# A change to a kernel

A Trainium2 kernel in raw Bass. Each change is traced through the code before it is run; then its result is given, and at the end why.

## The inputs

From the reference program:

~~~python
D_MODEL = 1024
BATCH = 1
SEQ = 512
DEPTH = 1
CONV_WIDTH = D_MODEL
CONV_K = 3
HEAD_DIM = 64
N_Q_HEADS = 8
N_KV_HEADS = 2
GQA_GROUP = N_Q_HEADS // N_KV_HEADS
WINDOW = 128
BLOCK = WINDOW
ROPE_THETA = 10000.0
Q_WIDTH = N_Q_HEADS * HEAD_DIM
KV_WIDTH = N_KV_HEADS * HEAD_DIM
D_FF = 2816
FFN_CONV_K = 3
EPS = 1e-5
IN_SIZES = (CONV_WIDTH, CONV_WIDTH, CONV_WIDTH, Q_WIDTH, KV_WIDTH, KV_WIDTH, D_MODEL, D_MODEL)
IN_WIDTH = sum(IN_SIZES)
IN_SPLITS = tuple(int(c) for c in np.cumsum(IN_SIZES)[:-1])
N_SB_HEADS = 8
N_FOX_HEADS = 8
SB_WIDTH = N_SB_HEADS * HEAD_DIM
FOX_WIDTH = N_FOX_HEADS * HEAD_DIM
MIX_WIDTH = SB_WIDTH + FOX_WIDTH
IN_WIDTH_2 = 3 * SB_WIDTH + 3 * FOX_WIDTH + N_FOX_HEADS
BLOCK_Q = 128
N_MOD = 9
EPS_2 = 1e-6
_drawn_inputs = setup_inputs
def setup_inputs(seed=0):
    out = dict(first_inputs(seed))
    for name, value in second_inputs(seed + 1).items():
        if name != "x":
            out[name + "_2"] = value
    return out
def setup_inputs(seed=0):
    import zlib
    import numpy as np
    out = dict(_drawn_inputs(seed))
    spreads = {}
    factors = {'b_attn_out': 4.341,
     'sinks': 5.548,
     'norm_ffn_w': 3.777,
     'ffn_conv_b': 5.4,
     'b_mod_2': 3.639,
     'g_ffn1_2': 6.342,
     'g_mix_2': 4.565,
     'g_q_2': 8.0,
     'g_k_2': 8.0,
     'g_ffn2_2': 7.942}
    for name, (base, spread) in spreads.items():
        noise = np.random.default_rng([zlib.crc32(name.encode()), seed]).standard_normal(out[name].shape)
        drawn = base * np.exp(spread * noise) if base else spread * noise
        out[name] = jnp.asarray(drawn.astype(out[name].dtype))
    for name, factor in factors.items():
        out[name] = (out[name] * factor).astype(out[name].dtype)
    return out
~~~

## The kernel

This version passes the check below. Parts that the changes do not touch are left out, as marked.

~~~python
from contextlib import ExitStack
import numpy as np
import concourse.bass as bass
from concourse import mybir
from concourse.alu_op_type import AluOpType as ALU
ACT = mybir.ActivationFunctionType
F32 = mybir.dt.float32
F32R = mybir.dt.float32r
I32 = mybir.dt.int32
AX_X = mybir.AxisListType.X
P = 128
SEQ = 512
TB = SEQ // P
D_MODEL = 1024
KC = D_MODEL // P
HEAD_DIM = 64
D_FF = 2816
FF_TILES = D_FF // P
FF_PARTS = (8, 8, 6)
N_SWA_HEADS = 8
IN1 = dict(cb=0, cc=1024, cx=2048, q=3072, k=3584, v=3712, gc=3840, ga=4864)
IN2 = dict(sq=0, sk=512, sv=1024, fq=1536, fk=2048, fv=2560, ff=3072)
# ... lines 23 to 30 stand in the diff
ROPE_THETA = 10000.0
TWO_PI = 6.283185307179586
PI_A = 6.28125
# ... lines 34 to 41 stand in the diff
TRI_OFF = (0, 512, 896, 1152)
TRI_N = (512, 384, 256, 128)
TRI = 1280
PACKED = ((0, 0, 512), (1, 512, 384), (2, 896, 384))
SB_BANKS = ((2, 3, 4), (5, 6, 7))
SB_OUT = 2
# ... lines 48 to 51 left out
VEC_TILES = (
# ... lines 53 to 55 left out
    (("b_mod_2", N_MOD * KC),),
# ... lines 57 to 67 left out
UNITS = []
U = {}
def stage_units(name, strips):
    U[name] = len(UNITS)
    UNITS.extend(strips)
# ... lines 73 to 76 left out
stage_units("mix_out", [("w_mix_out", t * P, 0, KC) for t in range(KC)])
def ffn_units(name, a, a0, b, b0, down):
    t0 = 0
    for part, tiles in enumerate(FF_PARTS):
        stage_units((name, "up", part), [s for t in range(t0, t0 + tiles) for s in ((a, a0 + t * P, 0, KC), (b, b0 + t * P, 0, KC))])
        stage_units((name, "down", part), [(down, t * P, t0, tiles) for t in range(KC)])
# ... lines 83 to 90 left out
N_UNITS = len(UNITS)
# ... lines 92 to 112 left out
def f32(t):
    return t.bitcast(F32)
def two_blocks(nc, d, out):
    ctx = ExitStack()
    with ctx:
        def sb(name, shape, dt=F32, stack=ctx):
# ... lines 119 to 127 stand in the diff
        ident = consts[:, C_IDENT:C_IDENT + P]
        ident_r = sb("ident_r", [P, P], F32R)
        ones = sb("ones", [P, P])
        mask_win = sb("mask_win", [P, 2 * P], F32R)
        mask_first = sb("mask_first", [P, 2 * P], F32R)
        tri_neg = sb("tri_neg", [P, P], F32R)
# ... lines 134 to 138 left out
        mod = sb("mod", [P, MOD_TILES])
        gains = sb("gains", [P, 6 * KC])
        c_act = sb("c_act", [P, KC])
# ... lines 142 to 148 left out
        with ExitStack() as r1:
            fq, fk, fv, sv = (sb(n, [P, KC // 2, SEQ], F32, r1) for n in ("fq", "fk", "fv", "sv"))
        with ExitStack() as r1:
            y_hi = sb("y_hi", [P, KC, SEQ], F32R, r1)
            y_lo = sb("y_lo", [P, KC, SEQ], F32R, r1)
            ctx.push(r1.pop_all())
        with ExitStack() as r2:
# ... lines 156 to 163 stand in the diff
            nf_lo = sb("nf_lo", [N_FOX, SEQ], F32R, r2)
            f_hi = sb("f_hi", [P, 2, SEQ], F32R, r2)
            f_lo = sb("f_lo", [P, 2, SEQ], F32R, r2)
        with ExitStack() as r2:
            g_conv = sb("g_conv", [P, KC, SEQ], F32, r2)
            q1 = sb("q1", [P, KC // 2, SEQ], F32, r2)
            k1 = sb("k1", [P, 2, SEQ], F32, r2)
            v1 = sb("v1", [P, TB, P], F32, r2)
            ctx.push(r2.pop_all())
        with ExitStack() as r3:
            mod_acc = sb("mod_acc", [P, MOD_TILES, P], F32, r3)
        with ExitStack() as r3:
            o_hi = sb("o_hi", [P, KC // 2, SEQ], F32R, r3)
            o_lo = sb("o_lo", [P, KC // 2, SEQ], F32R, r3)
        with ExitStack() as r3:
# ... lines 179 to 182 left out
            k_hi = sb("k_hi", [P, SEQ], F32R, r3)
            k_lo = sb("k_lo", [P, SEQ], F32R, r3)
            att_a = sb("att_a", [P, TRI], F32, r3)
            att_b = sb("att_b", [P, TRI], F32, r3)
            p_hi = sb("p_hi", [P, TRI], F32R, r3)
            p_lo = sb("p_lo", [P, TRI], F32R, r3)
# ... lines 189 to 195 stand in the diff
            sem(n) for n in ("const_in", "x_landed", "vec_landed", "pos_landed", "row_landed"))
        x_turned, x_set, vec_turned, vec_set = (sem(n) for n in ("x_turned", "x_set", "vec_turned", "vec_set"))
        pool_set, const_set, tables_set = sem("pool_set"), sem("const_set"), sem("tables_set")
        angle_set, silu_c_set = sem("angle_set"), sem("silu_c_set")
        act_own, dve_own, pe_own = sem("act_own"), sem("dve_own"), sem("pe_own")
        squared, summed, total_done, rstd_set = (sem(n) for n in ("squared", "summed", "total_done", "rstd_set"))
        normed, u_hi_set, u_lo_set, x_updated = (sem(n) for n in ("normed", "u_hi_set", "u_lo_set", "x_updated"))
        hidden_set, y_hi_set, y_lo_set, hidden_act = (sem(n) for n in ("hidden_set", "y_hi_set", "y_lo_set", "hidden_act"))
        hidden_pre = sem("hidden_pre")
        rotated, roped, v_turned, v_set, k_copied, kv_set = (
            sem(n) for n in ("rotated", "roped", "v_turned", "v_set", "k_copied", "kv_set"))
        q_hi_set, q_lo_set, v_hi_set, v_lo_set = (sem(n) for n in ("q_hi_set", "q_lo_set", "v_hi_set", "v_lo_set"))
        w_scored, w_peak, w_exped, w_prob, w_turned, w_valued, w_out = (
            sem(n) for n in ("w_scored", "w_peak", "w_exped", "w_prob", "w_turned", "w_valued", "w_out"))
# ... lines 210 to 219 stand in the diff
        sb_scored, sb_soft, sb_kept, sb_masked, sb_later, sb_exped, sb_valued, sb_out = (
            sem(n) for n in ("sb_scored", "sb_soft", "sb_kept", "sb_masked", "sb_later", "sb_exped", "sb_valued", "sb_out"))
        head_sq, head_total, head_root, head_normed = (sem(n) for n in ("head_sq", "head_total", "head_root", "head_normed"))
        fx_f, fx_scored, fx_peak, fx_exped, fx_prob, fx_turned, fx_valued, fx_out = (
            sem(n) for n in ("fx_f", "fx_scored", "fx_peak", "fx_exped", "fx_prob", "fx_turned", "fx_valued", "fx_out"))
        out_turned, out_copied, out_written = sem("out_turned"), sem("out_copied"), sem("out_written")
# ... lines 226 to 231 left out
        def strip(u):
            name, c, k0, n_k = UNITS[u]
            w = d[name] if len(d[name].shape) == 2 else d[name][0]
            return w.rearrange("(k p) n -> p k n", p=P)[:, k0:k0 + n_k, c:c + P]
        def tri(banks, j):
            return ps[:, banks[TRI_BANK[j]], TRI_COL[j]:TRI_COL[j] + TRI_N[j]]
        def packed(banks):
            return [(banks[b], at, n) for b, at, n in PACKED]
        EPS_COL = {EPS1: small[:, 0:1], EPS2: small[:, 1:2]}
# ... lines 241 to 247 stand in the diff
        for _s, _name in enumerate(("ffn1", "mix2", "ffn2")):
            GAIN[_name] = lambda c, s=_s: gains[:, s * KC + c:s * KC + c + 1]
            SHIFT[_name] = lambda c, s=_s: mod[:, 3 * s * KC + c:3 * s * KC + c + 1]
        EPS_OF = {"mix": EPS1, "ffn0": EPS1, "final": EPS1, "ffn1": EPS2, "mix2": EPS2, "ffn2": EPS2}
        def factor(s, c):
            return gains[:, (3 + s) * KC + c:(3 + s) * KC + c + 1]
        MOD_CUTS = (0, 36, 48, 60, MOD_TILES)
        MOD_BANK = (6, 5, 4, 4)
        def sync(e):
            e.dma_start(consts[:, :], d["consts"]).then_inc(const_in, 16)
            x_tok = d["x"][0].rearrange("(t p) n -> p t n", p=P)
# ... lines 259 to 267 stand in the diff
                ins.then_inc(act_own, 1)
                own[0] += 1
                e.wait_ge(act_own, own[0])
            def cut_hi(u):
# ... lines 272 to 281 stand in the diff
                    ready(c)
                    if n0 + c >= 2:
                        e.wait_ge(summed, n0 + c - 1)
                    e.activation(t_b[c % 2][:, :], x[:, c, :], ACT.Square).then_inc(squared, 1)
            def root(which):
                e.preload_act_table_set(LN_EXP)
                e.wait_ge(total_done, SQ[which] + 1)
                after_own(e.activation(rstd[:, :], bank(AUX), ACT.Ln, bias=EPS_COL[EPS_OF[which]], scale=1.0 / D_MODEL))
                e.activation(rstd[:, :], rstd[:, :], ACT.Exp, scale=-0.5).then_inc(rstd_set, 1)
            def norm(which, first_unit):
                root(which)
                if first_unit:
                    e.wait_ge(unit_done, first_unit)
# ... lines 295 to 316 left out
            e.dma_start(pos32.bitcast(I32), d["positions"].broadcast_to([P, SEQ])).then_inc(pos_landed, 16)
            e.dma_start(sink_c[:, :], d["sinks"].broadcast_to([P, N_SWA_HEADS])).then_inc(row_landed, 16)
            e.dma_start(bf_c[:, :], d["b_f_2"].broadcast_to([P, N_FOX])).then_inc(row_landed, 16)
            for c in range(KC):
                e.wait_ge(x_turned, c + 1)
                e.activation(x[:, c, :], bank(2 + c % 4), ACT.Copy).then_inc(x_set, 1)
            squares("mix", lambda c: e.wait_ge(x_set, c + 1))
            e.wait_ge(vec_set, 3)
            e.activation(c_act[:, :], vec[:, VEC["c_2"]:VEC["c_2"] + KC], ACT.Silu).then_inc(silu_c_set, 1)
# ... lines 326 to 333 left out
            for c in range(6):
                u = U["qkv"] + c
                cut_hi(u + 2)
                e.wait_ge(unit_done, u + 1)
# ... lines 338 to 345 left out
            e.activation(v1[:, :, :], bank(6).rearrange("p (t n) -> p t n", n=P), ACT.Copy).then_inc(v_set, 1)
            for kv in range(2):
                e.wait_ge(k_copied, 2)
                e.activation(k1[:, kv, :], bank(2 + kv), ACT.Copy).then_inc(kv_set, 1)
            def stage_heads(n, q_src, k_src, v_src):
                for h in range(2):
                    rows = slice(HEAD_DIM * h, HEAD_DIM * (h + 1))
                    e.activation(q_hi[rows, h, :], q_src[rows, :], ACT.Copy, scale=SCALE).then_inc(q_hi_set, 1)
                e.activation(k_hi[:, :], k_src, ACT.Copy).then_inc(q_hi_set, 1)
                if v_src is not None:
                    stage_values(v_src)
            def stage_values(v_src):
                for h in range(2):
                    cols = slice(HEAD_DIM * h, HEAD_DIM * (h + 1))
                    e.activation(v_hi[:, :, h, cols], v_src(h), ACT.Copy).then_inc(v_hi_set, 1)
# ... lines 361 to 367 left out
            def win_cut(n):
                e.wait_ge(w_turned, n + 1)
                for b, at, w in ((4, 0, 512), (5, 512, 384)):
                    e.activation(p_hi[:, at:at + w], ps[:, b, 0:w], ACT.Copy).then_inc(p_hi_set, 1)
            e.wait_ge(row_landed, 32)
            for r in range(4):
                for j in range(2):
                    t = 2 * r + j
                    for s, sec in enumerate(("cc", "cx", "cb", "gc")):
# ... lines 377 to 389 left out
                        if step == 5:
                            e.wait_ge(w_valued, 2 * r + 2)
                            e.activation(q1[:, r, :], bank(O_BANK), ACT.Copy).then_inc(w_out, 1)
                        cut_hi(u + 2)
                        if sec == "cc":
                            e.wait_ge(unit_done, u + 1)
                            e.wait_ge(y_lo_set, max(0, t - 1))
                            e.activation(t_b[j][:, :], ubank(u), ACT.Identity, bias=vcol("b_in", IN1["cc"] // P + t)).then_inc(bank_read[u % 2], 1)
                        elif sec == "cb":
                            e.wait_ge(bank_read[u % 2], u // 2 + 1)
                            e.activation(y_hi[:, t, :], t_b[j][:, :], ACT.Copy).then_inc(y_hi_set, 1)
                        elif sec == "gc":
                            e.wait_ge(unit_done, u + 1)
                            e.activation(g_conv[:, t, :], ubank(u), ACT.Sigmoid, bias=vcol("b_in", IN1["gc"] // P + t)).then_inc(bank_read[u % 2], 1)
            for c in range(KC // 2):
# ... lines 405 to 407 left out
                e.activation(o_hi[:, c, :], q1[:, c, :], ACT.Copy).then_inc(o_hi_set, 1)
            for c in range(KC):
                cut_hi(U["conv_out"] + c + 2)
            for t in range(KC):
                u = U["merge"] + 2 * t
                cut_hi(u + 2)
                e.wait_ge(unit_done, u + 1)
                if t >= 2:
                    e.wait_ge(y_lo_set, Y_FILL["merge"] + t - 1)
                e.activation(t_b[t % 2][:, :], ubank(u), ACT.Sigmoid, bias=vcol("b_in", IN1["ga"] // P + t)).then_inc(bank_read[u % 2], 1)
                cut_hi(u + 3)
                e.wait_ge(hidden_set, t + 1)
                e.activation(y_hi[:, t, :], t_b[t % 2][:, :], ACT.Copy).then_inc(y_hi_set, 1)
            residual(U["mix_out"], "ffn0")
            def ffn(f, last=None):
                for part, tiles in enumerate(FF_PARTS):
                    u0 = U[f, "up", part]
                    y0 = Y_FILL[f, part]
                    for t in range(tiles):
                        j = t % 2
                        g = sum(FF_PARTS[:part]) + t
                        u = u0 + 2 * t
                        cut_hi(u + 2)
                        e.wait_ge(unit_done, u + 1)
# ... lines 432 to 442 stand in the diff
                            if t < 2:
                                e.wait_ge(u_lo_set, (FILL[f"ffn{f}"] + 1) * KC)
                            e.activation(t_b[j][:, :], ubank(u), ACT.Silu).then_inc(bank_read[u % 2], 1)
                        cut_hi(u + 3)
                        e.wait_ge(bank_read[(u + 1) % 2], (u + 1) // 2 + 1)
                        e.activation(y_hi[:, t, :], t_b[j][:, :], ACT.Copy).then_inc(y_hi_set, 1)
                    if part < 2:
                        residual(U[f, "down", part])
# ... lines 451 to 456 left out
            e.wait_ge(mod_set, 1)
# ... lines 458 to 464 left out
            e.wait_ge(unit_done, u + 1)
            e.wait_ge(u_lo_set, (FILL["mix2"] + 1) * KC)
            e.activation(t_b[0][:, :], ubank(u), ACT.Copy).then_inc(bank_read[u % 2], 1)
            e.preload_act_table_set(LN_EXP)
            e.wait_ge(f_sum, 1)
            after_own(e.activation(fe, fa, ACT.Abs))
            after_own(e.activation(fe, fe, ACT.Exp, scale=-1.0))
            e.activation(fe, fe, ACT.Ln, bias=1.0).then_inc(f_log, 1)
            def sb_soft_plus(m):
# ... lines 474 to 478 left out
                after_own(ins)
                after_own(e.activation(a[:, :], a[:, :], ACT.Exp, scale=-1.0))
# ... lines 481 to 486 left out
            def project_v(u, dst, n, between=None):
                e.wait_ge(unit_done, u + 1)
                if n:
                    e.wait_ge(pv_turned, n)
                e.activation(v_t, ubank(u), ACT.Copy).then_inc(proj_v, 1)
                e.wait_ge(pv_turned, n + 1)
                e.activation(dst, ubank(u), ACT.Copy).then_inc(bank_read[u % 2], 1)
            for t in range(4):
                u = U["proj_s"] + 3 * t
                cut_hi(u + 2)
                e.wait_ge(unit_done, u + 1)
                e.wait_ge(mod_set, 4)
                e.activation(sq[:, t, :], ubank(u), ACT.Copy).then_inc(bank_read[u % 2], 1)
# ... lines 500 to 503 left out
            e.activation(nf_hi[:, :], ps[0:N_FOX, 5, :], ACT.Copy, scale=-1.0).then_inc(nf_hi_set, 1)
            for t in range(4):
# ... lines 506 to 513 left out
                e.wait_ge(unit_done, u + 1)
                e.activation(fq[:, t, :], ubank(u), ACT.Copy).then_inc(bank_read[u % 2], 1)
# ... lines 516 to 532 left out
                after_own(ins)
# ... lines 534 to 537 left out
                e.activation(sq[:, t, :], bank(SB_OUT), ACT.Copy).then_inc(sb_out, 1)
# ... lines 539 to 548 left out
            def fox_cut(m, ready, value):
                e.wait_ge(ready, value)
                for b, at, w in packed(FOX_BANKS[m % 2]):
                    e.activation(p_hi[:, at:at + w], ps[:, b, 0:w], ACT.Copy).then_inc(p_hi_set, 1)
# ... lines 553 to 555 left out
            for pair in range(4):
# ... lines 557 to 570 left out
                e.activation(fq[:, pair, :], bank(O_BANK), ACT.Copy).then_inc(fx_out, 1)
            e.wait_ge(fx_out, 4)
            e.wait_ge(sb_out, 4)
            for c in range(KC):
                src = (sq if c < KC // 2 else fq)[:, c % (KC // 2), :]
                e.activation(u_hi[:, c, :], src, ACT.Copy).then_inc(u_hi_set, 1)
# ... lines 577 to 580 left out
            for c in range(KC + 1):
                if c < KC:
                    cut_hi(u0 + c + 2)
                if c:
                    dst = (sq if c - 1 < KC // 2 else sk)[:, (c - 1) % (KC // 2), :]
                    e.wait_ge(out_turned, c)
                    e.activation(dst, bank(2 + (c - 1) % 4), ACT.Copy).then_inc(out_copied, 1)
        def vector(e):
            own = [0]
            def after_own(ins):
                ins.then_inc(dve_own, 1)
                own[0] += 1
                e.wait_ge(dve_own, own[0])
            def cut_lo(u):
                if u >= N_UNITS:
# ... lines 596 to 602 stand in the diff
                if c == 0:
                    if SQ[which]:
                        e.wait_ge(total_done, SQ[which])
                    e.tensor_copy(ssum[:, :], t_b[0][:, :]).then_inc(summed, 1)
                else:
                    e.wait_ge(summed, n)
                    e.tensor_tensor(ssum[:, :], ssum[:, :], t_b[c % 2][:, :], ALU.add).then_inc(summed, 1)
            def norm(which, first_unit):
# ... lines 611 to 613 left out
                def low(c):
                    e.wait_ge(u_hi_set, f * KC + c + 1)
                    if SHIFT[which] is None:
                        e.tensor_tensor(u_lo[:, c, :], t_b[c % 2][:, :], f32(u_hi[:, c, :]), ALU.subtract).then_inc(u_lo_set, 1)
                    else:
                        e.scalar_tensor_tensor(out=u_lo[:, c, :], in0=t_b[c % 2][:, :], scalar=SHIFT[which](c), in1=f32(u_hi[:, c, :]),
                                               op0=ALU.add, op1=ALU.subtract).then_inc(u_lo_set, 1)
                e.wait_ge(rstd_set, SQ[which] + 1)
                e.wait_ge(summed, SQ[which] * KC + KC)
                for c in range(KC):
# ... lines 624 to 626 left out
                    e.scalar_tensor_tensor(out=t_b[c % 2][:, :], in0=x[:, c, :], scalar=GAIN[which](c), in1=rstd[:, :],
                                           op0=ALU.mult, op1=ALU.mult).then_inc(normed, 1)
                low(KC - 2)
                low(KC - 1)
            def residual(u0, gain=None, which=None):
                for c in range(KC):
                    u = u0 + c
                    cut_lo(u + 2)
                    e.wait_ge(unit_done, u + 1)
                    if gain is None:
                        ins = e.tensor_tensor(x[:, c, :], x[:, c, :], ubank(u), ALU.add)
                    else:
                        ins = e.scalar_tensor_tensor(out=x[:, c, :], in0=ubank(u), scalar=gain(c), in1=x[:, c, :], op0=ALU.mult, op1=ALU.add)
# ... lines 640 to 645 stand in the diff
                else:
                    after_own(e.tensor_scalar(dst, src[:, 2:2 + SEQ], w_col(2), bias, ALU.mult, ALU.add))
                after_own(e.scalar_tensor_tensor(out=dst, in0=src[:, 1:1 + SEQ], scalar=w_col(1), in1=dst, op0=ALU.mult, op1=ALU.add))
                e.scalar_tensor_tensor(out=dst, in0=src[:, 0:SEQ], scalar=w_col(0), in1=dst, op0=ALU.mult, op1=ALU.add).then_inc(last_sem, 1)
            e.wait_ge(const_in, 16)
            e.wait_ge(pool_set, 3)
# ... lines 652 to 654 left out
            e.tensor_scalar(mask_first[:, 0:P], ones[:, :], MASKED, None, ALU.mult)
            e.tensor_copy(mask_first[:, P:2 * P], consts[:, C_GT:C_GT + P])
            e.tensor_copy(tri_neg[:, :], consts[:, C_TRIN:C_TRIN + P])
            e.tensor_scalar(ones_neg[:, :], ones[:, :], -1.0, None, ALU.mult)
# ... lines 659 to 669 left out
            after_own(e.tensor_copy(ang, pos32.bitcast(I32)))
            after_own(e.tensor_scalar(ang, ang, consts[:, C_FREQ:C_FREQ + 1], None, ALU.mult))
            for table, turn, add in ((sin_t, 0.0, 0.0), (cos_t, 0.25, TWO_PI / 4)):
                after_own(e.tensor_scalar(rnd, ang, 1.0 / TWO_PI, turn, ALU.mult, ALU.add))
                after_own(e.tensor_scalar(rnd, rnd, ROUND, None, ALU.add))
                after_own(e.tensor_scalar(rnd, rnd, ROUND, None, ALU.subtract))
                after_own(e.scalar_tensor_tensor(out=table, in0=rnd, scalar=-PI_A, in1=ang, op0=ALU.mult, op1=ALU.add))
                after_own(e.scalar_tensor_tensor(out=table, in0=rnd, scalar=-PI_B, in1=table, op0=ALU.mult, op1=ALU.add))
                if add:
                    after_own(e.tensor_scalar(table, table, add, None, ALU.add))
                e.tensor_scalar(table, table, 3.141592, -3.141592, ALU.min, ALU.max).then_inc(angle_set, 1)
            def rope(c):
# ... lines 682 to 684 left out
                e.tensor_tensor(t_b[0][:, :], bank(4 + c % 2), sin_t, ALU.mult)
                after_own(e.tensor_tensor(t_b[1][:, :], dst, cos_t, ALU.mult))
                e.tensor_tensor(dst, t_b[0][:, :], t_b[1][:, :], ALU.add).then_inc(roped, 1)
# ... lines 688 to 692 left out
            def stage_heads(n, q_src, k_src, v_src):
                for h in range(2):
                    rows = slice(HEAD_DIM * h, HEAD_DIM * (h + 1))
                    e.wait_ge(q_hi_set, 3 * n + h + 1)
                    e.scalar_tensor_tensor(out=q_lo[rows, h, :], in0=q_src[rows, :], scalar=SCALE, in1=f32(q_hi[rows, h, :]),
                                           op0=ALU.mult, op1=ALU.subtract).then_inc(q_lo_set, 1)
                e.wait_ge(q_hi_set, 3 * n + 3)
                e.tensor_tensor(k_lo[:, :], k_src, f32(k_hi[:, :]), ALU.subtract).then_inc(q_lo_set, 1)
                if v_src is not None:
                    stage_values(n, v_src)
            def stage_values(n, v_src):
                for h in range(2):
                    cols = slice(HEAD_DIM * h, HEAD_DIM * (h + 1))
                    e.wait_ge(v_hi_set, 2 * n + h + 1)
                    e.tensor_tensor(v_lo[:, :, h, cols], v_src(h), f32(v_hi[:, :, h, cols]), ALU.subtract).then_inc(v_lo_set, 1)
            def win_peak(n, head):
# ... lines 709 to 711 left out
                after_own(e.tensor_reduce(mx, s4, AX_X, ALU.max))
                e.tensor_scalar(nm, mx, sink_c[:, head:head + 1], -1.0, ALU.max, ALU.mult).then_inc(w_peak, 1)
            def win_divide(n):
                den, es = small[:, 12:16], small[:, 16:20]
                e.wait_ge(w_exped, n + 1)
                after_own(e.tensor_tensor(den, den, es, ALU.add))
                after_own(e.reciprocal(den, den))
                for b in range(TB):
                    w = att_a[:, b * W_N:(b + 1) * W_N]
                    ins = e.tensor_scalar(w, w, den[:, b:b + 1], None, ALU.mult)
                ins.then_inc(w_prob, 1)
            def cut_banks(pieces, n0):
                for i, (b, at, w) in enumerate(pieces):
                    e.wait_ge(p_hi_set, n0 + i + 1)
                    e.tensor_tensor(p_lo[:, at:at + w], ps[:, b, 0:w], f32(p_hi[:, at:at + w]), ALU.subtract).then_inc(p_lo_set, 1)
            e.wait_ge(row_landed, 32)
            for r in range(4):
                for j in range(2):
                    t = 2 * r + j
                    for s, sec in enumerate(("cc", "cx", "cb", "gc")):
# ... lines 732 to 745 left out
                        if sec == "cx":
                            e.wait_ge(unit_done, u + 1)
                            e.wait_ge(bank_read[(u - 1) % 2], (u - 1) // 2 + 1)
                            e.scalar_tensor_tensor(out=t_a[j][:, 2:2 + SEQ], in0=ubank(u), scalar=vcol("b_in", IN1["cx"] // P + t), in1=y,
                                                   op0=ALU.add, op1=ALU.mult).then_inc(bank_read[u % 2], 1)
                            e.wait_ge(bank_read[u % 2], u // 2 + 1)
                            conv(y, t_a[j], lambda tap: vcol("conv_mix_w", tap * KC + t), hidden_pre)
                        elif sec == "cb":
                            e.wait_ge(unit_done, u + 1)
                            e.wait_ge(hidden_pre, t + 1)
                            e.scalar_tensor_tensor(out=y, in0=ubank(u), scalar=vcol("b_in", IN1["cb"] // P + t), in1=y,
                                                   op0=ALU.add, op1=ALU.mult).then_inc(bank_read[u % 2], 1)
                            e.wait_ge(y_hi_set, t + 1)
                            e.tensor_tensor(y_lo[:, t, :], y, f32(y_hi[:, t, :]), ALU.subtract).then_inc(y_lo_set, 1)
            for c in range(KC // 2):
                e.wait_ge(o_hi_set, c + 1)
                e.tensor_tensor(o_lo[:, c, :], q1[:, c, :], f32(o_hi[:, c, :]), ALU.subtract).then_inc(o_lo_set, 1)
            for c in range(KC):
                u = U["conv_out"] + c
                cut_lo(u + 2)
                e.wait_ge(unit_done, u + 1)
                e.wait_ge(bank_read[(U["conv"] + 31) % 2], (U["conv"] + 31) // 2 + 1)
                e.tensor_tensor(g_conv[:, c, :], g_conv[:, c, :], ubank(u), ALU.mult).then_inc(bank_read[u % 2], 1)
            for t in range(KC):
# ... lines 770 to 772 left out
                cut_lo(u + 3)
                e.wait_ge(unit_done, u + 2)
                e.wait_ge(bank_read[u % 2], u // 2 + 1)
                e.scalar_tensor_tensor(out=t_a[j][:, 2:2 + SEQ], in0=ubank(u + 1), scalar=vcol("b_attn_out", t), in1=t_b[j][:, :],
                                       op0=ALU.add, op1=ALU.mult).then_inc(bank_read[(u + 1) % 2], 1)
                e.wait_ge(bank_read[(u + 1) % 2], (u + 1) // 2 + 1)
# ... lines 779 to 792 stand in the diff
                    y0 = Y_FILL[f, part]
                    for t in range(tiles):
                        j = t % 2
                        g = sum(FF_PARTS[:part]) + t
                        u = u0 + 2 * t
                        cut_lo(u + 2)
# ... lines 799 to 801 left out
                        cut_lo(u + 3)
                        e.wait_ge(unit_done, u + 2)
                        if f == 0:
                            e.wait_ge(hidden_act, g + 1)
                        else:
                            e.wait_ge(bank_read[u % 2], u // 2 + 1)
# ... lines 808 to 818 stand in the diff
                b = MOD_BANK[n]
                return t0, t1, b
            def mod_gains(t0, t1, b, s, turned):
                e.wait_ge(mod_turned, turned)
                after_own(e.tensor_tensor(mod[:, t0:t1], ps[:, b, t0:t1], vec[:, VEC["b_mod_2"] + t0:VEC["b_mod_2"] + t1], ALU.add))
                g = VEC[("g_ffn1_2", "g_mix_2", "g_ffn2_2")[s]]
                sc = mod[:, (3 * s + 1) * KC:(3 * s + 2) * KC]
                e.scalar_tensor_tensor(out=gains[:, s * KC:(s + 1) * KC], in0=sc, scalar=1.0, in1=vec[:, g:g + KC], op0=ALU.add, op1=ALU.mult)
                ga = mod[:, (3 * s + 2) * KC:(3 * s + 3) * KC]
                ins = e.tensor_scalar(gains[:, (3 + s) * KC:(4 + s) * KC], ga, 1.0, 0.5 if s != 1 else 1.0, ALU.add, ALU.mult)
# ... lines 829 to 831 left out
            for c in range(KC + 1):
                if c < KC:
                    e.scalar_tensor_tensor(out=x[:, c, :], in0=x[:, c, :], scalar=vcol("norm_final_w", c), in1=rstd[:, :],
                                           op0=ALU.mult, op1=ALU.mult).then_inc(x_updated, 1)
                if c:
                    add_square("ffn1", c - 1)
            mod_gains(0, 36, 6, 0, 1).then_inc(mod_set, 1)
            e.wait_ge(mod_set, 1)
            norm("ffn1", U[1, "up", 0])
            mod_gains(36, 48, 5, 1, 2).then_inc(mod_set, 1)
            e.wait_ge(mod_set, 2)
            ffn(1, lambda c: factor(0, c), "mix2")
            norm("mix2", U["gate_f"])
            e.wait_ge(mod_turned, 4)
            ins = mod_gains(48, MOD_TILES, 4, 2, 4)
            ins.then_inc(mod_set, 2)
            e.wait_ge(mod_set, 4)
# ... lines 849 to 853 left out
            e.tensor_tensor(fa.rearrange("p (t n) -> p t n", n=N_FOX), bank(6).rearrange("p (t n) -> p t n", n=P)[:, :, P - N_FOX:P],
                            bf_c[:, :].unsqueeze(1).broadcast_to([P, TB, N_FOX]), ALU.add).then_inc(f_sum, 1)
            e.wait_ge(f_log, 1)
            e.scalar_tensor_tensor(out=fl, in0=fa, scalar=0.0, in1=fe, op0=ALU.min, op1=ALU.subtract).then_inc(f_exp, 1)
            for t in range(4):
# ... lines 859 to 861 left out
                e.wait_ge(unit_done, u + 2)
# ... lines 863 to 867 left out
            e.scalar_tensor_tensor(out=nf_lo[:, :], in0=ps[0:N_FOX, 5, :], scalar=-1.0, in1=f32(nf_hi[:, :]),
                                   op0=ALU.mult, op1=ALU.subtract).then_inc(nf_lo_set, 1)
            def sb_keep(m):
                n = m % 2
                e.wait_ge(sb_soft, m + 1)
                for b, at, w in packed(SB_BANKS[n]):
                    ins = e.scalar_tensor_tensor(out=att[n][:, at:at + w], in0=ps[:, b, 0:w], scalar=0.0, in1=att[n][:, at:at + w], op0=ALU.max, op1=ALU.add)
# ... lines 875 to 877 left out
            def sb_cut(n, ready, values):
                for i, (_, at, w) in enumerate(PACKED):
                    e.wait_ge(ready, values[i])
                    after_own(e.tensor_copy(p_hi[:, at:at + w], att[n][:, at:at + w]))
                    e.tensor_tensor(p_lo[:, at:at + w], att[n][:, at:at + w], f32(p_hi[:, at:at + w]), ALU.subtract).then_inc(p_lo_set, 1)
            for t in range(4):
# ... lines 884 to 893 left out
                e.wait_ge(unit_done, u + 2)
# ... lines 895 to 902 left out
                for c, (dst, g) in enumerate(((fq, "g_q_2"), (fk, "g_k_2"))):
                    e.scalar_tensor_tensor(out=dst[:, t, :], in0=dst[:, t, :], scalar=vcol(g, t), in1=t_b[c][:, :],
                                           op0=ALU.mult, op1=ALU.mult).then_inc(head_normed, 1)
            def fox_peak(m, pair):
# ... lines 907 to 913 left out
                after_own(ins)
                after_own(e.tensor_tensor(mx, mx, gate, ALU.add))
                e.tensor_tensor(nm, gate, mx, ALU.subtract).then_inc(fx_peak, 1)
            def fox_divide(m):
# ... lines 918 to 920 left out
                after_own(e.reciprocal(den, den))
                for b in range(TB):
                    j = TB - 1 - b
                    w = att[n][:, TRI_OFF[j]:TRI_OFF[j] + TRI_N[j]]
                    ins = e.tensor_scalar(w, w, den[:, b:b + 1], None, ALU.mult)
# ... lines 926 to 941 left out
            for c in range(KC):
                src = (sq if c < KC // 2 else fq)[:, c % (KC // 2), :]
                e.wait_ge(u_hi_set, FILL["heads"] * KC + c + 1)
                e.tensor_tensor(u_lo[:, c, :], src, f32(u_hi[:, c, :]), ALU.subtract).then_inc(u_lo_set, 1)
            residual(U["w_o"], lambda c: factor(1, c), "ffn2")
            norm("ffn2", U[2, "up", 0])
            ffn(2, lambda c: factor(2, c))
        def gpsimd(e):
            e.memset(ones[:, :], 1.0).then_inc(pool_set, 1)
            e.memset(t_a[0][:, 0:2], 0.0).then_inc(pool_set, 1)
            e.memset(t_a[1][:, 0:2], 0.0).then_inc(pool_set, 1)
            for t in (q_hi, q_lo, v_hi, v_lo):
# ... lines 954 to 978 stand in the diff
            for t in (f_hi, f_lo):
                e.memset(f32(t[:]), 0.0).then_inc(pool_set, 1)
            for m in range(8):
                a = att[m % 2]
                e.wait_ge(sb_kept, m + 1)
                for j in range(TB):
# ... lines 985 to 989 left out
            for pair in range(4):
                e.wait_ge(fx_scored, 2 * pair)
                for n in range(2):
                    for t, src in ((f_hi, nf_hi), (f_lo, nf_lo)):
                        h = pair * 2 + n
                        e.tensor_tensor(t[0:N_FOX, n, :], f32(src[:, :]), consts[0:N_FOX, C_IDENT + h:C_IDENT + h + 1].broadcast_to([N_FOX, SEQ]),
                                        ALU.mult).then_inc(fx_f, 1)
# ... lines 997 to 1001 left out
        def tensor(e):
            def mm(out_, lhsT, rhs, start, stop=True, skip=False):
                return e.matmul(out_, lhsT, rhs, start=start, stop=stop, skip_group_check=skip)
            def turn(out_, in_, n=P):
                return e.transpose(out_, in_, consts[0:n, C_IDENT:C_IDENT + n])
            def three(out_, left, right, start, stop, skip=False):
                mm(out_, left[0], right[0], start, skip, skip=skip and not start)
                mm(out_, left[0], right[1], False, skip, skip=skip)
# ... lines 1010 to 1016 stand in the diff
                for k in range(n_k):
                    if ready:
                        e.wait_ge(ready[0], ready[1] + k + 1)
                    ins = three(ubank(u), (w_hi[c][:, k, :], w_lo[c][:, k, :]), (acts[0][:, k, :], acts[1][:, k, :]), k == 0, k == n_k - 1)
                ins.then_inc(unit_done, 1)
            u_act, y_act, o_act = (u_hi, u_lo), (y_hi, y_lo), (o_hi, o_lo)
# ... lines 1023 to 1110 left out
            for c in range(KC):
                unit(U["conv_out"] + c, y_act, (y_lo_set, 0) if c == 0 else None)
# ... lines 1113 to 1115 left out
            for c in range(KC):
                unit(U["mix_out"] + c, y_act, (y_lo_set, Y_FILL["merge"]) if c == 0 else None)
            def ffn(f):
                for part, tiles in enumerate(FF_PARTS):
                    for t in range(2 * tiles):
                        unit(U[f, "up", part] + t, u_act, (u_lo_set, FILL[f"ffn{f}"] * KC) if part == t == 0 else None)
                    if f == 2 and part == 2:
                        break
                    for c in range(KC):
                        unit(U[f, "down", part] + c, y_act, (y_lo_set, Y_FILL[f, part]) if c == 0 else None)
            def mod_columns(n):
                t0, t1 = MOD_CUTS[n], MOD_CUTS[n + 1]
                for t in range(t0, t1):
                    ins = mm(ps[:, MOD_BANK[n], t:t + 1], mod_acc[:, t, :], ones[:, 0:1], True, True)
                ins.then_inc(mod_turned, 1)
# ... lines 1131 to 1139 stand in the diff
            mod_columns(1)
            ffn(1)
            e.wait_ge(mod_set, 2)
            mod_columns(2)
            total("mix2")
            mod_columns(3)
# ... lines 1146 to 1148 left out
            e.wait_ge(mod_set, 1)
# ... lines 1150 to 1171 left out
            e.wait_ge(mod_set, 2)
# ... lines 1173 to 1261 left out
            for c in range(KC + 1):
                if c < KC:
                    unit(u0 + c, y_act, (y_lo_set, Y_FILL[2, 2]) if c == 0 else None)
# ... lines 1265 to 1278 left out
NAMES = ("x", "positions", "norm_mix_w", "w_in", "b_in", "conv_mix_w", "w_conv_out", "w_attn_out", "b_attn_out",
         "sinks", "w_mix_out", "norm_ffn_w", "w_ffn_up", "ffn_conv_w", "ffn_conv_b", "w_ffn_down", "norm_final_w",
         "c_2", "w_mod_2", "b_mod_2", "g_ffn1_2", "w1_gate_2", "w1_up_2", "w1_down_2", "g_mix_2", "w_in_2", "b_f_2",
         "g_q_2", "g_k_2", "w_o_2", "g_ffn2_2", "w2_gate_2", "w2_up_2", "w2_down_2")
def kernel(**inputs):
# ... lines 1284 to 1289 left out
    out = nc.dram_tensor("out", (1, SEQ, D_MODEL), F32, kind="ExternalOutput").ap()
    two_blocks(nc, d, out)
    return run_bass_kernel_spmd(nc, [arrays], core_ids=[0]).results[0]["out"]
~~~

## The check

Each version is built for the chip and then run in the instruction-level simulator with its race detector on. The run must end, and the outputs must be finite and agree with the reference within bounds. A version can fail by a data race, a semaphore race, a deadlock, NaN or inf, wrong values, a read of memory that it has not written, or a refusal by the build. The simulator fills memory that was never written with NaN and refuses most reads of bytes that still belong to an earlier tile.

## Change 1, to the kernel above

~~~diff
--- before.py
+++ after.py
@@ -23,8 +23,9 @@
 N_FOX = 8
 N_MOD = 9
 MOD_TILES = N_MOD * KC
-MOD_V = 16
-MOD_POOL = MOD_TILES - MOD_V
+MOD_CHUNKS = N_MOD * KC
+MOD_RING = 3
+MOD_LAG = 3
 EPS1 = 1e-5
 EPS2 = 1e-6
 MASKED = -1e30
@@ -34,8 +35,7 @@
 PI_B = float(np.float32(TWO_PI - PI_A))
 ROUND = 12582912.0
 SCALE = HEAD_DIM ** -0.5
-RAW = 4
-CUT = 2
+SLOTS = 4
 LN_EXP = "natural_log_exp_and_others"
 TRI_BANK = (0, 1, 2, 2)
 TRI_COL = (0, 0, 0, 256)
@@ -119,9 +119,12 @@
             return stack.enter_context(nc.sbuf_tensor(name, shape, dt))
         def sem(name):
             return ctx.enter_context(nc.semaphore(name))
-        w_raw = [sb(f"w_raw{n}", [P, KC, P]) for n in range(RAW)]
-        w_hi = [sb(f"w_hi{n}", [P, KC, P], F32R) for n in range(CUT)]
-        w_lo = [sb(f"w_lo{n}", [P, KC, P], F32R) for n in range(CUT)]
+        w_hi = [sb(f"w_hi{n}", [P, KC, P], F32R) for n in range(SLOTS)]
+        with ExitStack() as r0:
+            w_raw = [sb(f"w_raw{n}", [P, KC, P], F32, r0) for n in range(SLOTS)]
+        with ExitStack() as r0:
+            w_lo = [sb(f"w_lo{n}", [P, KC, P], F32R, r0) for n in range(SLOTS)]
+            ctx.push(r0.pop_all())
         x = sb("x", [P, KC, SEQ])
         vec = sb("vec", [P, 3 * P])
         consts = sb("consts", [P, N_CONST])
@@ -156,8 +159,7 @@
             x_in = sb("x_in", [P, TB, D_MODEL], F32, r2)
             vec_rows = sb("vec_rows", [P, 3, P], F32, r2)
         with ExitStack() as r2:
-            mod_raw_v = [sb(f"mod_raw_v{n}", [P, KC, P], F32, r2) for n in range(2)]
-            mod_raw = [sb(f"mod_raw{n}", [P, KC, P], F32, r2) for n in range(2)]
+            mod_raw = [sb(f"mod_raw{n}", [P, D_MODEL], F32, r2) for n in range(MOD_RING)]
         with ExitStack() as r2:
             sq, sk = (sb(n, [P, KC // 2, SEQ], F32, r2) for n in ("sq", "sk"))
             nf_hi = sb("nf_hi", [N_FOX, SEQ], F32R, r2)
@@ -189,7 +191,7 @@
             ctx.push(r3.pop_all())
         ps = ctx.enter_context(nc.psum_tensor("ps", [P, 8, SEQ], F32))
         att = (att_a, att_b)
-        raw_in = [sem(f"raw_in{n}") for n in range(RAW)]
+        raw_in = [sem(f"raw_in{n}") for n in range(SLOTS)]
         hi_cut, lo_cut, unit_done = sem("hi_cut"), sem("lo_cut"), sem("unit_done")
         bank_read = [sem(f"bank_read{n}") for n in range(2)]
         const_in, x_landed, vec_landed, pos_landed, row_landed = (
@@ -210,10 +212,8 @@
         p_hi_set, p_lo_set = sem("p_hi_set"), sem("p_lo_set")
         o_hi_set, o_lo_set, gated, g_set, ga_set, at_set = (
             sem(n) for n in ("o_hi_set", "o_lo_set", "gated", "g_set", "ga_set", "at_set"))
-        mod_in = [sem(f"mod_in{n}") for n in range(2)]
-        mod_in_v = [sem(f"mod_in_v{n}") for n in range(2)]
-        mod_taken_v = [sem(f"mod_taken_v{n}") for n in range(2)]
-        mod_pool, mod_turned, mod_set = sem("mod_pool"), sem("mod_turned"), sem("mod_set")
+        mod_in = [sem(f"mod_in{n}") for n in range(MOD_RING)]
+        mod_taken, mod_turned, mod_set = sem("mod_taken"), sem("mod_turned"), sem("mod_set")
         f_set, f_turned, f_sum, f_log, f_exp, fc_summed, fc_set, fc_turned, nf_hi_set, nf_lo_set = (
             sem(n) for n in ("f_set", "f_turned", "f_sum", "f_log", "f_exp", "fc_summed", "fc_set", "fc_turned", "nf_hi_set", "nf_lo_set"))
         proj_v, pv_turned, proj_vset = sem("proj_v"), sem("pv_turned"), sem("proj_vset")
@@ -241,7 +241,7 @@
         v_t = t_a[0][:, 2:2 + SEQ]
         pos32 = t_a[0][:, 2:2 + SEQ]
         ang, rnd, cos_t, sin_t = att_a[:, 0:SEQ], att_a[:, SEQ:2 * SEQ], att_b[:, 0:SEQ], att_b[:, SEQ:2 * SEQ]
-        w_mod = d["w_mod_2"][0].rearrange("(k p) n -> p k n", p=P)
+        w_mod = d["w_mod_2"][0]
         out_tok = out[0].rearrange("(t p) n -> p t n", p=P)
         GAIN = {"mix": lambda c: vcol("norm_mix_w", c), "ffn0": lambda c: vcol("norm_ffn_w", c)}
         SHIFT = {"mix": None, "ffn0": None}
@@ -259,9 +259,17 @@
             for tb in range(TB):
                 e.dma_start(x_in[:, tb, :], x_tok[:, tb, :]).then_inc(x_landed, 16)
             for u in range(N_UNITS):
-                if u >= RAW:
-                    e.wait_ge(lo_cut, u - RAW + 1)
-                e.dma_start(w_raw[u % RAW][:, 0:UNITS[u][3], :], strip(u)).then_inc(raw_in[u % RAW], 16)
+                if u >= SLOTS:
+                    e.wait_ge(unit_done, u - SLOTS + 1)
+                e.dma_start(w_raw[u % SLOTS][:, 0:UNITS[u][3], :], strip(u)).then_inc(raw_in[u % SLOTS], 16)
+                m = u - U["mix_out"] - MOD_LAG
+                if 0 <= m < MOD_CHUNKS:
+                    k, s0 = m % KC, (m // KC) * D_MODEL
+                    if m < MOD_RING:
+                        e.wait_ge(hidden_set, KC)
+                    else:
+                        e.wait_ge(mod_taken, m - MOD_RING + 1)
+                    e.dma_start(mod_raw[m % MOD_RING][:, :], w_mod[k * P:(k + 1) * P, s0:s0 + D_MODEL]).then_inc(mod_in[m % MOD_RING], 16)
         def scalar(e):
             own = [0]
             def after_own(ins):
@@ -272,10 +280,8 @@
                 if u >= N_UNITS:
                     return
                 n_k = UNITS[u][3]
-                e.wait_ge(raw_in[u % RAW], 16 * (u // RAW + 1))
-                if u >= CUT:
-                    e.wait_ge(unit_done, u - CUT + 1)
-                e.activation(w_hi[u % CUT][:, 0:n_k, :], w_raw[u % RAW][:, 0:n_k, :], ACT.Copy).then_inc(hi_cut, 1)
+                e.wait_ge(raw_in[u % SLOTS], 16 * (u // SLOTS + 1))
+                e.activation(w_hi[u % SLOTS][:, 0:n_k, :], w_raw[u % SLOTS][:, 0:n_k, :], ACT.Copy).then_inc(hi_cut, 1)
             def squares(which, ready):
                 n0 = SQ[which] * KC
                 for c in range(KC):
@@ -432,11 +438,6 @@
                         e.wait_ge(y_lo_set, y0 + t - 1)
                         if f == 0:
                             e.activation(t_a[j][:, 2:2 + SEQ], ubank(u), ACT.Copy).then_inc(bank_read[u % 2], 1)
-                            if part < 2:
-                                m = g
-                                if m >= 2:
-                                    e.wait_ge(mod_taken_v[j], m // 2)
-                                e.dma_start(mod_raw_v[j][:, :, :], w_mod[:, :, (MOD_POOL + m) * P:(MOD_POOL + m + 1) * P]).then_inc(mod_in_v[j], 16)
                             e.wait_ge(hidden_pre, KC + g + 1)
                             e.activation(t_b[j][:, :], t_b[j][:, :], ACT.Silu).then_inc(hidden_act, 1)
                         else:
@@ -596,7 +597,7 @@
                     return
                 n_k = UNITS[u][3]
                 e.wait_ge(hi_cut, u + 1)
-                e.tensor_tensor(w_lo[u % CUT][:, 0:n_k, :], w_raw[u % RAW][:, 0:n_k, :], f32(w_hi[u % CUT][:, 0:n_k, :]), ALU.subtract).then_inc(lo_cut, 1)
+                e.tensor_tensor(w_lo[u % SLOTS][:, 0:n_k, :], w_raw[u % SLOTS][:, 0:n_k, :], f32(w_hi[u % SLOTS][:, 0:n_k, :]), ALU.subtract).then_inc(lo_cut, 1)
             def add_square(which, c):
                 n = SQ[which] * KC + c
                 e.wait_ge(squared, n + 1)
@@ -640,6 +641,18 @@
                     ins.then_inc(bank_read[u % 2], 1)
                     if which:
                         add_square(which, c)
+                    mod_chunk(u - 2 - U["mix_out"])
+            def mod_chunk(m):
+                if not 0 <= m < MOD_CHUNKS:
+                    return
+                s, k = m // KC, m % KC
+                acc, r = mod_acc[:, s * KC:(s + 1) * KC, :].rearrange("p t n -> p (t n)"), mod_raw[m % MOD_RING][:, :]
+                e.wait_ge(mod_in[m % MOD_RING], 16 * (m // MOD_RING + 1))
+                if k == 0:
+                    e.tensor_scalar(acc, r, c_act[:, 0:1], None, ALU.mult).then_inc(mod_taken, 1)
+                else:
+                    e.wait_ge(mod_taken, m)
+                    e.scalar_tensor_tensor(out=acc, in0=r, scalar=c_act[:, k:k + 1], in1=acc, op0=ALU.mult, op1=ALU.add).then_inc(mod_taken, 1)
             def conv(dst, src, w_col, last_sem, bias=None):
                 if bias is None:
                     after_own(e.tensor_scalar(dst, src[:, 2:2 + SEQ], w_col(2), None, ALU.mult))
@@ -779,14 +792,8 @@
                 e.tensor_tensor(t_b[j][:, :], t_a[j][:, 2:2 + SEQ], g_conv[:, t, :], ALU.add).then_inc(hidden_set, 1)
                 e.wait_ge(y_hi_set, Y_FILL["merge"] + t + 1)
                 e.tensor_tensor(y_lo[:, t, :], t_b[j][:, :], f32(y_hi[:, t, :]), ALU.subtract).then_inc(y_lo_set, 1)
+            e.wait_ge(silu_c_set, 1)
             residual(U["mix_out"], None, "ffn0")
-            def mod_tile(m):
-                r = mod_raw_v[m % 2]
-                e.wait_ge(mod_in_v[m % 2], 16 * (m // 2 + 1))
-                after_own(e.tensor_tensor(r[:, :, :], r[:, :, :], c_act[:, :].unsqueeze(2).broadcast_to([P, KC, P]), ALU.mult))
-                for h in (4, 2):
-                    after_own(e.tensor_tensor(r[:, 0:h, :], r[:, 0:h, :], r[:, h:2 * h, :], ALU.add))
-                e.tensor_tensor(mod_acc[:, MOD_POOL + m, :], r[:, 0, :], r[:, 1, :], ALU.add).then_inc(mod_taken_v[m % 2], 1)
             def ffn(f, gain=None, last=None, final=False):
                 for part, tiles in enumerate(FF_PARTS):
                     u0 = U[f, "up", part]
@@ -808,11 +815,11 @@
                         e.tensor_tensor(t_b[j][:, :], t_b[j][:, :], ubank(u + 1), ALU.mult).then_inc(bank_read[(u + 1) % 2], 1)
                         e.wait_ge(y_hi_set, y0 + t + 1)
                         e.tensor_tensor(y_lo[:, t, :], t_b[j][:, :], f32(y_hi[:, t, :]), ALU.subtract).then_inc(y_lo_set, 1)
-                        if f == 0 and part < 2:
-                            mod_tile(g)
+                        if f == 0:
+                            mod_chunk(u - 2 - U["mix_out"])
+                            mod_chunk(u - 1 - U["mix_out"])
                     residual(U[f, "down", part], gain, last if part == 2 else None)
             norm("ffn0", U[0, "up", 0])
-            e.wait_ge(silu_c_set, 1)
             ffn(0, None, "final")
             def mod_columns(n, s):
                 t0, t1 = MOD_CUTS[n], MOD_CUTS[n + 1]
@@ -954,25 +961,6 @@
                 e.memset(f32(t[:]), 0.0).then_inc(pool_set, 1)
             e.memset(small[:, 0:1], EPS1).then_inc(pool_set, 1)
             e.memset(small[:, 1:2], EPS2).then_inc(pool_set, 1)
-            e.wait_ge(silu_c_set, 1)
-            e.wait_ge(y_lo_set, 16)
-            e.wait_ge(unit_done, U["mix_out"])
-            for n in range(2):
-                e.dma_start(mod_raw[n][:, :, :], w_mod[:, :, n * P:(n + 1) * P]).then_inc(mod_in[n], 16)
-            k = 0
-            for m in range(MOD_POOL):
-                r = mod_raw[m % 2]
-                e.wait_ge(mod_in[m % 2], 16 * (m // 2 + 1))
-                e.tensor_tensor(r[:, :, :], r[:, :, :], c_act[:, :].unsqueeze(2).broadcast_to([P, KC, P]), ALU.mult).then_inc(mod_pool, 1)
-                e.wait_ge(mod_pool, 4 * m + 1)
-                e.tensor_tensor(r[:, 0:4, :], r[:, 0:4, :], r[:, 4:8, :], ALU.add).then_inc(mod_pool, 1)
-                e.wait_ge(mod_pool, 4 * m + 2)
-                e.tensor_tensor(r[:, 0:2, :], r[:, 0:2, :], r[:, 2:4, :], ALU.add).then_inc(mod_pool, 1)
-                e.wait_ge(mod_pool, 4 * m + 3)
-                e.tensor_tensor(mod_acc[:, m, :], r[:, 0, :], r[:, 1, :], ALU.add).then_inc(mod_pool, 1)
-                if m + 2 < MOD_POOL:
-                    e.wait_ge(mod_pool, 4 * m + 4)
-                    e.dma_start(r[:, :, :], w_mod[:, :, (m + 2) * P:(m + 3) * P]).then_inc(mod_in[m % 2], 16)
             e.wait_ge(mod_turned, 4)
             for t in (q_hi, q_lo, v_hi, v_lo):
                 e.memset(f32(t[:]), 0.0).then_inc(pool_set, 1)
@@ -1010,7 +998,7 @@
                 return mm(out_, left[1], right[0], False, stop or skip, skip=skip)
             def unit(u, acts, ready=None):
                 n_k = UNITS[u][3]
-                c = u % CUT
+                c = u % SLOTS
                 e.wait_ge(lo_cut, u + 1)
                 if u >= 2:
                     e.wait_ge(bank_read[u % 2], u // 2)
@@ -1131,9 +1119,7 @@
             total("ffn0")
             ffn(0)
             total("final")
-            e.wait_ge(mod_pool, 4 * MOD_POOL)
-            e.wait_ge(mod_taken_v[0], 8)
-            e.wait_ge(mod_taken_v[1], 8)
+            e.wait_ge(mod_taken, MOD_CHUNKS)
             mod_columns(0)
             e.wait_ge(rstd_set, SQ["final"] + 1)
             total("ffn1")
~~~

### Trace

1. The hunks, in order.
- Constants: `MOD_V`, `MOD_POOL` give way to `MOD_CHUNKS` = 72, `MOD_RING` = 3, `MOD_LAG` = 3; `RAW`, `CUT` give way to `SLOTS` = 4.
- Allocation: `w_hi` has 4 slots; `w_raw` is freed at the end of its `r0`, and `w_lo` (4 slots, F32R) is allocated after it, so on the same bytes.
- `mod_raw`: three [128, 1024] tiles in the `r2` region; `mod_raw_v` removed.
- Semaphores: `mod_in[0..2]`, `mod_taken`; `mod_in_v`, `mod_taken_v`, `mod_pool` removed.
- `w_mod` keeps its [1024, 9216] layout.
- `sync`: slot reuse waits on `unit_done`; the mod chunks are loaded here, gated by `hidden_set` and `mod_taken`.
- `cut_hi` loses its `unit_done` wait; the ScalarE mod DMA is removed.
- `cut_lo` runs in place over the aliased bytes.
- `mod_chunk` is new on VectorE, called in `residual` and in `ffn(0)`; the `silu_c_set` wait moves up; `mod_tile` removed.
- The GpSimd mod block is removed with its waits on `silu_c_set`, `y_lo_set` ≥ 16 and `unit_done` ≥ `U["mix_out"]`.
- TensorE: slot index `u % SLOTS`; waits `mod_taken` ≥ 72.

2. Weight ring. The DMA for unit u waits `unit_done` ≥ u−3, so unit u−4, the last reader of `w_hi[u%4]` and `w_lo[u%4]`, is complete. Unit u−4 itself waited `lo_cut` ≥ u−3, which followed `hi_cut`. For u = 4: `unit_done` ≥ 1, then `raw_in[0]` reaches 32, which `cut_hi(4)` waits for. The dropped wait in `cut_hi` is carried by this chain. Unit u reads `w_lo` only after `lo_cut` ≥ u+1, when `cut_lo` has written rows `0:n_k` under that name; the next DMA writes `w_raw` under its name before `cut_hi` and `cut_lo` read it. `cut_lo` has one read and one write at identical addresses, a `tensor_tensor` with no partial overlap. Weights stay at 48 KiB per partition (4+2+2 tiles before, 4+4 now); `mod_raw` shrinks from 16 to 12 KiB.

3. Call count. Let M = `U["mix_out"]`; m is counted as u − M − 2 on VectorE. `mix_out` holds offsets 0–7; `ffn(0)` holds 16+8+16+8+12+8 = 68 units, offsets 8–75. `residual(mix_out)` gives m = −2..5; the up loop at offset u0+2t gives u−2 and u−1, so part 0 gives 6..21; down 0 gives 22..29; the last down residual, offsets 68–75, gives 66..73, cut to 71. Every m in 0..71 occurs once and in order, so `mod_taken` reaches 72. Later `residual` calls have m > 71 and return, given that they start at offset 76 or more.

4. Deadlock? DMA of chunk m follows the weight DMA of offset m+3, which waits for unit m−1, and waits for `mod_taken` ≥ m−2, that is chunk m−3. In `residual`, VectorE at offset u runs `cut_lo(u+2)`, then chunk u−2. Weight u+2 sits on `sync` behind chunk u−2's DMA, which needs chunk u−5: done earlier. In the up loop, `cut_lo(u+3)` needs `sync` past chunk u−1's DMA, which needs `mod_taken` ≥ u−3, chunk u−4; the previous trip ran chunks u−4 and u−3. At t = 0 of part 0 (u = 8): chunk 7's DMA needs chunk 4, run in the residual. For m = 0..2 the wait `hidden_set` ≥ 8 stands after weight M+3; the merge loop's last `cut_lo` is M+1, so `hidden_set` reaches 8 without it. No cycle appears.

5. Ring and arithmetic. `mod_in[m%3]` has one DMA in flight, since the next needs `mod_taken` ≥ m+1. Chunk 71 waits `mod_in[2]` ≥ 16·24. For k > 0, `mod_taken` ≥ m orders the read of `acc` after the previous chunk; k = 0 writes a fresh slice of `mod_acc`. Element [p, s·8+t, n] sums over k of `w_mod[k·128+p, s·1024+t·128+n]`·`c_act[p,k]`, the same as the removed tree, in another order. `c_act` is covered by `e.wait_ge(silu_c_set, 1)` ahead of the residual.

6. What does `mod_acc` overlay? The `r3` region: `o_hi`, `o_lo` and the attention tiles. The removed GpSimd block waited `unit_done` ≥ M. Chunk 0 runs at offset 2 of the residual, after `e.wait_ge(unit_done, u + 1)` with u = M+2, so the merge units that read `o_act` are complete. That wait closes this one.

7. What does `mod_raw` overlay? The `r2` region, whose kept tenant starts with `g_conv` ([128, 8, 512] fp32, 16 KiB, 2 KiB per tile). `mod_raw[0]` covers `g_conv[:, 0:2]`, `mod_raw[1]` tiles 2–3, `mod_raw[2]` tiles 4–5. The last readers of `g_conv` are on VectorE in the merge loop: `e.tensor_tensor(t_b[j][:, :], t_a[j][:, 2:2 + SEQ], g_conv[:, t, :], ALU.add).then_inc(hidden_set, 1)`. The first three DMAs wait `hidden_set` ≥ 8.

8. Does 8 mean the end of the merge loop? It does only if nothing increments `hidden_set` earlier. ScalarE's merge loop waits `e.wait_ge(hidden_set, t + 1)` for t = 0..7 in the passing code, so merge trip t makes the count t+1. The conv stage increments `hidden_pre`, not `hidden_set`: `conv(y, t_a[j], ..., hidden_pre)`. So 8 is reached by the read of `g_conv[:, 7]`. Each increment sits on the reading instruction itself, and all eight come from VectorE, so all eight reads are complete. The earlier writes to `g_conv`, by ScalarE's sigmoid and VectorE's `conv_out` multiply, precede those reads through `bank_read` waits and the loop's data chain. The still older tenants `x_in` and `vec_rows` were consumed before `x_set` and `vec_set`, upstream of every unit. `sync` also holds `unit_done` ≥ M at that point, from the weight DMA of M+3.

9. Next tenants. `sq`, `sk` reuse the `r2` bytes, written by ScalarE (`sq`) and VectorE (`sk`), each after its own `e.wait_ge(mod_set, 4)`; `mod_set` follows `mod_turned`, which follows TensorE's `mod_taken` ≥ 72, so all reads of `mod_raw` are done. GpSimd's memsets over `r3` still wait `mod_turned` ≥ 4, after the last `mod_columns` read of `mod_acc`. `pool_set` counts are untouched by the removed block.

10. Neighbours on VectorE. `mod_chunk` touches only `mod_acc`, `mod_raw` and `c_act`; `add_square` and the `y_lo` subtraction beside it use `t_b`, `ssum`, `y_hi`. Both tensor inputs and the pointer scalar start at partition 0 in SBUF. The DMA is fp32 to fp32 from SP, 4 KiB per row, with no cast. `mod_taken` is incremented by one engine only, and waits on it name exact counts.

11. Alias naming. `w_raw[n]` and `w_lo[n]` have equal sizes and the same order, so slot n meets slot n; `fq..sv` and `y_hi`, `y_lo` share bytes by the same construct. `cut_lo` reads bytes last written as `w_raw` and writes them as `w_lo`. For down units with `n_k` = 6, rows 6–7 are neither written nor read. A float32r operand is produced by a VectorE write, as before. How the build treats a DMA-written fp32 tensor that shares bytes with a float32r matmul operand, the Trainium skill does not say.

12. Weighing. No wait cycle, no miscount and no unordered access was found. The riskiest new access is the DMA into `w_raw[u % SLOTS]` over bytes that TensorE reads as `w_lo`; `e.wait_ge(unit_done, u - SLOTS + 1)` closes it. Second is the DMA over `g_conv`, closed by `e.wait_ge(hidden_set, KC)`. The remaining doubt is the treatment of the in-place alias. The forecast is a pass.

Verdict before the run: it passes the check (chance of passing: 76 in 100).

### Result

The version passed the check. It also gave the right result on a Trainium2 chip.

## Why change 1 passed

A near version deadlocked:

~~~text
DeadlockException: Deadlock detected!
simulate(): machine quiescent with 24 timeline(s) still parked — deadlock:
  core 0 I-1321: parked on SemWait { wait: SyncWait { sync_type: semaphore, id: 103, ant_name: Some("raw_in3"), wait_mode: sem_ge_imm, wait_value: Some(256), wait_reg: None }, receive_overhead_ns: 4 }
  core 0 I-180: parked on SemWait { wait: SyncWait { sync_type: semaphore, id: 134, ant_name: Some("hidden_set"), wait_mode: sem_ge_imm, wait_value: Some(8), wait_reg: None }, receive_overhead_ns: 0 }
[cut]
~~~

From that version to this one (the hunks that bear on the fault; 6 others are left out):

~~~diff
--- before.py
+++ after.py
@@ -26,4 +26,5 @@
 MOD_CHUNKS = N_MOD * KC
 MOD_RING = 3
+MOD_LAG = 3
 EPS1 = 1e-5
 EPS2 = 1e-6
@@ -257,8 +260,8 @@
                 e.dma_start(x_in[:, tb, :], x_tok[:, tb, :]).then_inc(x_landed, 16)
             for u in range(N_UNITS):
-                if u >= RAW:
-                    e.wait_ge(lo_cut, u - RAW + 1)
-                e.dma_start(w_raw[u % RAW][:, 0:UNITS[u][3], :], strip(u)).then_inc(raw_in[u % RAW], 16)
-                m = u - U["mix_out"]
+                if u >= SLOTS:
+                    e.wait_ge(unit_done, u - SLOTS + 1)
+                e.dma_start(w_raw[u % SLOTS][:, 0:UNITS[u][3], :], strip(u)).then_inc(raw_in[u % SLOTS], 16)
+                m = u - U["mix_out"] - MOD_LAG
                 if 0 <= m < MOD_CHUNKS:
                     k, s0 = m % KC, (m // KC) * D_MODEL
@@ -641,7 +642,7 @@
                     if which:
                         add_square(which, c)
-                    mod_chunk(u - U["mix_out"])
+                    mod_chunk(u - 2 - U["mix_out"])
             def mod_chunk(m):
-                if m >= MOD_CHUNKS:
+                if not 0 <= m < MOD_CHUNKS:
                     return
                 s, k = m // KC, m % KC
@@ -816,6 +817,6 @@
                         e.tensor_tensor(y_lo[:, t, :], t_b[j][:, :], f32(y_hi[:, t, :]), ALU.subtract).then_inc(y_lo_set, 1)
                         if f == 0:
-                            mod_chunk(u - U["mix_out"])
-                            mod_chunk(u + 1 - U["mix_out"])
+                            mod_chunk(u - 2 - U["mix_out"])
+                            mod_chunk(u - 1 - U["mix_out"])
                     residual(U[f, "down", part], gain, last if part == 2 else None)
             norm("ffn0", U[0, "up", 0])
~~~

The most fragile place is the `sync` queue, which now carries weight loads and mod loads in one stream, so `e.wait_ge(hidden_set, KC)` holds back every weight DMA behind it. The rule comes from the code: a wait on `sync` must stand after every weight load that its producer needs.

Let M = `U["mix_out"]`. VectorE raises `hidden_set` to 8 in the last merge trip, u = M−2, after `cut_lo(u + 3)`, which needs weight M+1.

The near version had `m = u - U["mix_out"]`, so the wait stood right after weight M, and weight M+1 was never issued. The message shows both ends: I-180 is parked on `hidden_set` ≥ 8, likely `sync`, and I-1321 on `raw_in3` ≥ 256, likely ScalarE's `cut_hi`. 256 = 16·16 gives u // 4 = 15 and slot 3, unit 63, likely M+1.

`m = u - U["mix_out"] - MOD_LAG` moves the wait behind weight M+3. That DMA waits only for `unit_done` ≥ M, which needs `cut_lo(M−1)` from the trip before. VectorE's chunk index moves with it: `mod_chunk(u - 2 - U["mix_out"])` needs `sync` past weight u+1 only, which `cut_lo(u + 2)` already required. In the starting kernel this stream held no such wait; GpSimd and ScalarE issued the mod loads.

The trace in hindsight. Step 4 decided it: it placed the `hidden_set` wait after weight M+3 and the merge loop's last `cut_lo` at M+1, the cycle in which the near version parked. Step 2's size is false: a [128, 8, 128] four-byte tile is 4 KiB per partition, so the eight weight tiles take 32 KiB before and after, not 48 KiB; the slip does not touch the verdict. Step 7's byte map of `mod_raw` over `g_conv` and step 3's placing of later units at offset 76 or more rested on staging and allocation behaviour that is not printed; step 9's order for `sq`, `sk` rested partly on left-out lines. The pass settles step 11's doubt: the build accepted the `w_raw`/`w_lo` alias, and the run on the chip gave the right result with it.

To carry over. When a second DMA stream with its own waits is merged into an engine queue that already feeds a prefetch ring, find for each new wait the furthest load its producer needs (here `cut_lo(u + 3)`) and check that this load is issued before the wait.
